# A change to a kernel

A Trainium2 kernel in Tile for eight cores. Each change is traced through the code before it is run; then its result is given, and at the end why.

## The inputs

From the reference program:

~~~python
D_MODEL = 1024
BATCH = 1
SEQ = 256
DEPTH = 2
CHUNK = 64
Q_BLOCK = 128
D_FF = 2816
NORM_EPS = 1e-6
A_HEADS = 4
A_QK_DIM = 64
A_V_DIM = 2 * A_QK_DIM
A_WIDTH = A_HEADS * A_V_DIM
A_COLS = 3 * A_WIDTH
B_HEAD_DIM = 64
B_WIDTH = D_MODEL - A_WIDTH
B_HEADS = B_WIDTH // B_HEAD_DIM
B_DECAY_RANK = 64
B_A_RANK = 64
B_GATE_RANK = 128
B_VRES_RANK = 32
B_LN_EPS = 64e-5
B_COLS = 3 * B_WIDTH + B_DECAY_RANK + B_A_RANK + B_GATE_RANK
B_SPLITS = [B_WIDTH, 2 * B_WIDTH, 3 * B_WIDTH, 3 * B_WIDTH + B_DECAY_RANK,
            3 * B_WIDTH + B_DECAY_RANK + B_A_RANK]
EVEN_IN = A_COLS + B_COLS
C_HEADS = 4
C_QK_DIM = D_MODEL // C_HEADS
C_V_DIM = 2 * C_QK_DIM
C_QK_WIDTH = C_HEADS * C_QK_DIM
C_V_WIDTH = C_HEADS * C_V_DIM
ODD_IN = 2 * C_QK_WIDTH + 2 * C_V_WIDTH
N_EVEN = (DEPTH + 1) // 2
N_ODD = DEPTH // 2
kernel_name = 'hybrid_diffattn_rwkv7_retention_macaron'
~~~

The reference program's inputs, by name, type and shape, before any split over the cores:

~~~text
x: bfloat16 [1, 256, 1024]
norms: bfloat16 [2, 6, 1024]
ffn_wgu: bfloat16 [2, 2, 1024, 5632]
ffn_wd: bfloat16 [2, 2, 2816, 1024]
even_w_in: bfloat16 [1, 1024, 3328]
even_w_out: bfloat16 [1, 1024, 1024]
diff_lam: bfloat16 [1, 4, 64]
diff_subln: bfloat16 [1, 128]
rwkv_mu: bfloat16 [1, 1792]
rwkv_vec: bfloat16 [1, 7, 512]
rwkv_w_up: bfloat16 [1, 64, 512]
rwkv_a_up: bfloat16 [1, 64, 512]
rwkv_g_up: bfloat16 [1, 128, 512]
rwkv_v0: bfloat16 [0, 512]
rwkv_v_down: bfloat16 [0, 512, 32]
rwkv_v_up: bfloat16 [0, 32, 512]
odd_w_in: bfloat16 [1, 1024, 6144]
odd_w_out: bfloat16 [1, 2048, 1024]
~~~

## The kernel

This version passes the check below. Parts that the changes do not touch are left out, as marked.

~~~python
import math
import numpy as np
import ml_dtypes
import concourse.bass as bass
import concourse.tile as tile
from concourse import mybir
BF = mybir.dt.bfloat16
F32 = mybir.dt.float32
I32 = mybir.dt.int32
A = mybir.AluOpType
AF = mybir.ActivationFunctionType
NR = 8
SEQ = 256
D = 1024
T = 128
KT = 8
# ... lines 17 to 29 left out
def _shared_consts():
    p = np.arange(128)
    ident = np.eye(128, dtype=np.float32)
    ones = np.full((128, 128), 1.0 / 1024, np.float32)
    blk64 = (p[:, None] // 64 == p[None, :] // 64).astype(np.float32)
    cent = ident - blk64 / 64
    strict_u = (p[:, None] < p[None, :]).astype(np.float32)
    incl_u = (p[:, None] <= p[None, :]).astype(np.float32)
    strict_l = strict_u.T
    blk16 = (p[:, None] // 16 == p[None, :] // 16).astype(np.float32)
    parts = [ident, ones, cent, strict_u, incl_u, ones * 2, strict_u * blk16, strict_l * blk16]
# ... lines 41 to 47 stand in the diff
    for c in range(NR):
# ... lines 49 to 63 stand in the diff
    def add(self, gen, ready):
        self.streams.append([gen, ready, None])
    def run(self):
        while self.streams:
            best = None
# ... lines 69 to 78 left out
            try:
                r = next(s[0])
# ... lines 81 to 83 left out
            if r[0] == "stop":
                self.events.setdefault("stopped", []).append(s)
                self.streams.remove(s)
            elif r[0] == "wait":
                s[2] = r[1]
            elif r[0] == "set":
                self.events[r[1]] = s[1] + r[2]
            elif r[0] == "spawn":
                self.add(r[1], s[1])
# ... lines 93 to 97 left out
class K:
    def __init__(self, tc, ins, outs):
        self.tc, self.nc, self.ins, self.outs = tc, tc.nc, ins, outs
    def wt(self, H, shape, dt, tag, bufs=1):
        return self.work.tile(shape, dt, tag=f"{tag}{H}", name=f"{tag}{H}", bufs=bufs)
    def pmm(self, H, dt=F32):
        return self.ps.tile([128, 512 if dt is F32 else 1024], dt, tag=f"mm{H}", name=f"mm{H}", bufs=2)
    def pst(self, H, dt=F32):
        return self.ps.tile([128, 512 if dt is F32 else 1024], dt, tag=f"st{H}", name=f"st{H}", bufs=1)
    def pat(self, H, dt=F32):
        return self.ps.tile([128, 512 if dt is F32 else 1024], dt, tag="at", name="at", bufs=1)
    def rsq(self, H, src, parts, n, eps, tag):
        nc = self.nc
        ln = self.wt(H, [128, n], F32, tag + "l")[0:parts, :]
        out = self.wt(H, [128, n], F32, tag + "o")[0:parts, :]
        if eps is None:
            nc.scalar.activation(ln, src, AF.Ln)
        else:
            nc.scalar.activation(ln, src, AF.Ln, bias=eps[0:parts, :])
        nc.scalar.activation(out, ln, AF.Exp, scale=-0.5)
        return out
    def sig_of(self, out, e):
        self.nc.scalar.activation(e, e, AF.Ln, bias=self.one1[0:e.shape[0], :])
        self.nc.scalar.activation(out, e, AF.Exp, scale=-1.0)
    def wdma(self, out, in_):
        i = self.nc.sync.dma_start(out=out, in_=in_)
        if self.paced is not None:
            if len(self.paced) >= 3:
                self.tc.add_manual_dep(
                    i.ins, self.paced[-3].ins.name,
                    mybir.DependencyInfo(mybir.DependencyClass.Sync, mybir.DependencyReason.DATA),
                    reason="pace weight loads")
            self.paced.append(i)
# ... lines 131 to 137 stand in the diff
        xo = C.tile([32, D], BF, name="xo")
        nc.sync.dma_start(out=xa[0][:], in_=ins["x"][0, 0:128, :])
        nc.scalar.dma_start(out=sc[:, 0:512], in_=shared[:, 0:512])
        nc.scalar.dma_start(out=nrow[:], in_=ins["norms"].rearrange("l i (k p) -> (l i k) p", p=128))
        nc.scalar.dma_start(out=xa[1][:], in_=ins["x"][0, 128:256, :])
        pid = nc.sync.partition_id()
        h = pid // 2
        m = pid % 2
        self.wgu, self.wd = {}, {}
        self.paced = None
        def ffn_gu(l, i, split):
            wg = W.tile([128, KT, 2 * FF], BF, tag="wgu", name=f"wgu{l}{i}", bufs=2)
            src = ins["ffn_wgu"]
            for k0 in range(0, KT, split):
                s = src[l, i, k0 * 128:(k0 + split) * 128, :].rearrange("(k p) (g c) -> p k g c", p=128, g=2)
                for g in range(2):
                    self.wdma(out=wg[:, k0:k0 + split, g * FF:(g + 1) * FF],
                                      in_=s[:, :, g, bass.ds(pid * FF, FF)])
            self.wgu[l, i] = wg
        def ffn_d(l, i):
            wd = W.tile([128, 3, D], BF, tag="wd", name=f"wd{l}{i}", bufs=2)
            s = ins["ffn_wd"]
            for j in range(2):
                self.wdma(out=wd[:, j, :], in_=s[l, i, j * 128:(j + 1) * 128, :])
            self.wdma(out=wd[0:96, 2, :], in_=s[l, i, 256:352, :])
            self.wd[l, i] = wd
        ffn_gu(0, 0, 2)
        for H in range(2):
            self.wdma(out=xo[16 * H:16 * H + 16, :], in_=ins["x"][0, bass.ds(pid * 16 + 128 * H, 16), :])
        ffn_d(0, 0)
        prow = C.tile([32, 128], BF, name="prow")
# ... lines 169 to 171 left out
        two = lambda ap, n: ap.unsqueeze(1).to_broadcast([n, 2, 64])
        for i in range(3):
            self.wdma(out=prow[i:i + 1, :].rearrange("o (a c) -> o a c", a=2),
                      in_=two(mu[0:1, bass.ds(512 * i + pid * 64, 64)], 1))
        self.wdma(out=prow[3:5, :], in_=mu[0:1, 1536:1792].rearrange("o (a c) -> (o a) c", a=2))
        self.wdma(out=prow[5:12, :].rearrange("o (a c) -> o a c", a=2), in_=two(ins["rwkv_vec"][0, :, :], 7))
        self.wdma(out=prow[12:13, 0:64], in_=ins["diff_subln"][0:1, bass.ds(m * 64, 64)])
        wup = C.tile([64, 64], BF, name="wup")
        aup = C.tile([128, 64], BF, name="aup")
        gup = C.tile([128, 64], BF, name="gup")
        self.wdma(out=wup[:], in_=ins["rwkv_w_up"][0])
# ... lines 183 to 192 stand in the diff
        self.paced = []
        self.wdma(out=sc[:, 512:1408], in_=shared[:, 512:1408])
        self.xin, self.xo, self.sc = xa, xo, sc
        self.ident = sc[:, 0:128]
        self.ones = sc[:, 128:256]
        self.cent = sc[:, 256:384]
        self.su_iu = sc[:, 384:640]
        self.su_sl16 = sc[:, 768:1024]
        self.off16 = sc[:, 1024:1152]
# ... lines 202 to 206 left out
        cols = [(576, None, 256), (448, 2048 + pid * 64, 64), (384, 1536 + pid * 64, 64), (512, 2560 + pid * 64, 64),
                (0, h * 128, 128), (128, 512 + h * 128, 128), (256, 1024 + pid * 64, 64),
                (320, 1024 + h * 128 + (1 - m) * 64, 64)]
        for dst, off, n in cols:
            s = src[0, :, 3072:3328] if off is None else src[0, :, bass.ds(off, n)]
            self.wdma(out=we[:, :, dst:dst + n], in_=s.rearrange("(k p) c -> p k c", p=128))
        self.we = we
        woe = W.tile([128, D], BF, name="woe")
        self.wdma(out=woe[0:64, :], in_=ins["even_w_out"][0, bass.ds(pid * 64, 64), :])
        self.wdma(out=woe[64:128, :], in_=ins["even_w_out"][0, bass.ds(512 + pid * 64, 64), :])
        self.woe = woe
        ffn_gu(0, 1, 2)
        ffn_d(0, 1)
        ffn_gu(1, 0, 2)
        ffn_d(1, 0)
# ... lines 222 to 227 stand in the diff
            self.wdma(out=wo[:, :, dst:dst + 256],
                              in_=src[0, :, bass.ds(off, 256)].rearrange("(k p) c -> p k c", p=128))
        self.wo = wo
        ffn_gu(1, 1, 2)
        ffn_d(1, 1)
    def prep_small(self):
        nc, C, W = self.nc, self.cp, self.work
        pt = self.pst(0, BF)
        nc.tensor.transpose(pt[:, 0:96], self.nrow[:], self.ident[0:96, 0:96])
        g = C.tile([128, 2, 6, KT], F32, name="g")
# ... lines 238 to 241 left out
    def prep_x(self):
        nc, C = self.nc, self.cp
        ptx = self.pst(1, BF)
        for k in range(KT):
            nc.tensor.transpose(ptx[:, k * 32:(k + 1) * 32], self.xo[:, k * 128:(k + 1) * 128], self.ident[0:32, 0:32])
        self.x, self.x2 = [], []
        for H in range(2):
            x = C.tile([128, KT, 16], F32, name=f"x{H}")
            nc.vector.tensor_copy(x[:], ptx[:, 0:256].rearrange("p (k t) -> p k t", k=KT)[:, :, H * 16:H * 16 + 16])
            self.x.append(x)
            x2 = C.tile([128, KT, 16], BF, name=f"x2{H}")
            nc.scalar.activation(x2[:], x[:], AF.Square)
            self.x2.append(x2)
    def prep_even(self):
        nc, C, W = self.nc, self.cp, self.work
        pt = self.pat(1, BF)
        nc.tensor.transpose(pt[:, 0:32], self.prow[:], self.ident[0:32, 0:32])
        pv = C.tile([128, 32], F32, name="pv")
        nc.vector.tensor_copy(pv[:], pt[:, 0:32])
        one_m = C.tile([128, 5], F32, name="one_m")
        nc.vector.tensor_scalar(one_m[:], pv[:, 0:5], -1.0, 1.0, A.mult, A.add)
        self.mu, self.one_m = pv, one_m
        v = lambda i: pv[:, 5 + i:6 + i]
        hw = C.tile([128, 4], F32, name="hw")
        nc.vector.tensor_scalar(hw[:, 0:2], pv[:, 5:7], -1.0, None, A.mult)
        nc.vector.tensor_scalar(hw[:, 2:3], v(3), -1.0, 1.0, A.mult, A.add)
        self.w0n, self.a0n, self.kaq = (hw[:, i:i + 1] for i in range(3))
        self.kk_g, self.ka, self.rk_g, self.lnw, self.lnb = v(2), v(3), v(4), v(5), v(6)
        sl = C.tile([64, 1], F32, name="sl")
        nc.vector.tensor_scalar(sl[:], pv[0:64, 12:13], 0.8, None, A.mult)
        self.subln = sl[:]
        lp = C.tile([1, 2, 64], F32, name="lp")
# ... lines 274 to 276 left out
        ls = C.tile([1, 2], F32, name="ls")
        nc.vector.reduce_sum(ls[:], lp[:], axis=mybir.AxisListType.X)
        nc.scalar.activation(ls[:], ls[:], AF.Exp)
        lam = C.tile([1, 1], F32, name="lam")
        nc.vector.scalar_tensor_tensor(lam[:], ls[:, 1:2], -1.0, ls[:, 0:1], A.mult, A.add)
        nc.vector.tensor_scalar(lam[:], lam[:], -1.0, -0.2, A.mult, A.add)
        onef = C.tile([1, 128], F32, name="onef")
# ... lines 284 to 286 left out
        nlam = C.tile([128, 1], F32, name="nlam")
        nc.vector.tensor_copy(nlam[:], pl[:, 0:1])
        self.nlam = nlam[:]
        self.zerof = C.tile([128, 128], F32, name="zerof")
        nc.vector.memset(self.zerof[:], 0.0)
    def first_h(self, H):
        nc = self.nc
        x = self.xin[H]
        sq = self.work.tile([128, D], BF, tag="junk", name="fsq")
        ss = self.wt(H, [128, 1], F32, "fss")
        nc.scalar.activation(sq[:], x[:], AF.Square, scale=1.0 / 32, accum_out=ss[:])
        rs = self.rsq(H, ss[:], 128, 1, self.eps6, "fr")
# ... lines 299 to 317 left out
    def out_proj(self, H, lhs_list, rhs_list, extra=None):
# ... lines 319 to 321 left out
        for hb in range(2):
            ps = self.pmm(H)
# ... lines 324 to 339 left out
    def exchange_rs(self, key, part, n=128):
# ... lines 341 to 344 left out
        inc = cc.remote_dma_broadcast_einops(lv, part[:], remote_sem=sem, rearrange="R p S f -> S p R f")
        cc.wait_inc(sem, inc, acquire=[land[:]])
        return lv
    def exchange_ag(self, key, src, n):
# ... lines 349 to 352 left out
        inc = cc.remote_dma_broadcast_einops(lv, src, remote_sem=sem, repeat="R p f -> S p R f")
        cc.wait_inc(sem, inc, acquire=[land[:]])
        return lv
    def reduce_norm(self, H, lv, gi, gnext, key, scale=None):
# ... lines 357 to 364 left out
        S = self.wt(H, [128, KT, 48], BF, "S48")
# ... lines 366 to 376 left out
        ps = self.pat(H)
        for k in range(KT):
            nc.tensor.matmul(ps[:, 0:n], lhsT=self.ones, rhs=S[:, k, 0:n], start=(k == 0), stop=(k == KT - 1))
        if gnext is not None:
            for k in range(KT):
                nc.tensor.matmul(ps[:, 48:64], lhsT=self.ones, rhs=self.x2[H][:, k, :], start=(k == 0), stop=(k == KT - 1))
        rs = self.rsq(H, ps[:, 0:16], 128, 16, self.eps6, "r1")
        rb = rs.unsqueeze(1).to_broadcast([128, KT, 16])
        if gnext is None:
            nc.vector.tensor_tensor(fg[:], fg[:], rb, A.mult)
            nc.vector.tensor_tensor(x[:], x[:], fg[:], A.add)
            yield (200, 700)
            return None
        v = self.wt(H, [128, 16], F32, "vss")
        nc.vector.tensor_tensor(v[:], rs, ps[:, 32:48], A.mult)
        nc.vector.tensor_tensor(v[:], v[:], ps[:, 16:32], A.add)
        nc.vector.tensor_tensor(v[:], v[:], rs, A.mult)
        nc.vector.tensor_tensor(v[:], v[:], ps[:, 48:64], A.add)
        rs2 = self.rsq(H, v[:], 128, 16, self.eps6, "r2")
        nc.vector.tensor_tensor(fg[:], fg[:], rb, A.mult)
        nc.vector.tensor_tensor(x[:], x[:], fg[:], A.add)
        xg = self.wt(H, [128, KT, 16], F32, "xg")
        gb2 = self.g[:, gnext[0], gnext[1], :].unsqueeze(2).to_broadcast([128, KT, 16])
        nc.vector.tensor_tensor(xg[:], x[:], gb2, A.mult)
        hs = self.wt(H, [128, 16, KT], BF, "hs")
        nc.vector.tensor_tensor(hs[:].rearrange("p t k -> p k t"), xg[:], rs2.unsqueeze(1).to_broadcast([128, KT, 16]), A.mult)
        nc.scalar.activation(self.x2[H][:], x[:], AF.Square)
        lv = self.exchange_ag(("a",) + key + (H,), hs[:].rearrange("p t k -> p (t k)"), 128)
# ... lines 405 to 407 left out
    def ffn(self, l, i, h, H):
        nc = self.nc
        wg, wd = self.wgu[l, i], self.wd[l, i]
        act = self.wt(H, [128, 3, T], BF, "act")
        s = self.wt(H, [128, 3, T], F32, "fs")
        bank = [self.pmm(H), self.pmm(H), self.pst(H)]
        reg = lambda n: bank[n // 2][:, (n % 2) * 128:(n % 2) * 128 + 128]
        def silu(sz, j0, j1, g):
            o = s[0:sz, j0:j1, :]
            nc.scalar.activation(o, g, AF.Exp, scale=-1.0)
            self.sig_of(o, o)
            nc.vector.tensor_tensor(o, o, g, A.mult)
        for n in range(6):
# ... lines 421 to 425 left out
            elif n == 3:
# ... lines 427 to 430 left out
            nc.vector.tensor_tensor(act[0:sz, j, :], s[0:sz, j, :], reg(3 + j)[0:sz, :], A.mult)
        part = yield from self.out_proj(H, [wd[0:sz, j, :] for j, sz in enumerate(FSZ)],
                                        [act[0:sz, j, :] for j, sz in enumerate(FSZ)])
        lv = self.exchange_rs(("r", l, 2 * i, H), part)
        yield (770, 2300)
# ... lines 436 to 508 stand in the diff
        c0, n = self.ZT[t]
        if n == 128:
            self.mmk(z[:, 1 + 128 * H:129 + 128 * H], self.we, c0, n, h)
        else:
            self.mmk(z[64 * H:64 * H + 64, 1:129], self.we, c0, n, h)
    def even_first(self, h):
        self.z = {"wa": self.pmm(0), "k": self.pmm(0)}
        rv = self.pmm(1)
        self.z["r"], self.z["v"] = rv[:, 0:129], rv[:, 256:385]
        self.z["g"] = self.pmm(1)
        for t in ("wa", "k", "r", "v", "g"):
            self.nc.vector.memset(self.z[t][0:self.ZT[t][1], 0:1], 0.0)
        for t in ("wa", "k", "r", "v", "g"):
            self.zproj(0, t, h)
# ... lines 523 to 614 stand in the diff
            nc.tensor.matmul(ps1[H][:, 0:256], lhsT=bk[hs, 0:128], rhs=ar[hs, :], start=True, stop=True)
            nc.tensor.matmul(ps1[H][:, 256:384], lhsT=ar[hs, 0:128], rhs=bk[hs, 0:128], start=True, stop=True)
        quad = lambda t: t.rearrange("p (h a t) -> p h a t", h=2, a=2)
# ... lines 618 to 626 stand in the diff
        vc = jt("vc", BF)
        X = jt("X", BF, 192)
# ... lines 629 to 635 stand in the diff
            pq = [self.pst(0), self.pst(1)]
# ... lines 637 to 672 stand in the diff
                nc.scalar.copy(P[:, H * 256:H * 256 + n], pp[H][:, 0:n])
        pp = [self.pst(0), self.pst(1)]
        for H in range(2):
            nc.tensor.matmul(pp[H][:, 0:128], lhsT=hh(To, H), rhs=hh(NM, H), start=True, stop=True)
            nc.tensor.matmul(pp[H][:, 128:256], lhsT=hh(NM, H), rhs=hh(To, H), start=True, stop=True)
        P = jt("UT", BF, 512, 2)
        evac(P, pp, 256)
        py1 = self.pmm(0)
        for H in range(2):
            nc.tensor.matmul(py1[:, cols[H]], lhsT=hh(NM, H), rhs=X[:, cols[H]], start=True, stop=True)
# ... lines 683 to 685 left out
        for lev in range(3):
            if lev < 2:
                p2 = [self.pst(0), self.pst(1)]
                for H in range(2):
                    P0, P1 = P[:, H * 256:H * 256 + 128], P[:, H * 256 + 128:H * 256 + 256]
                    nc.tensor.matmul(p2[H][:, 0:128], lhsT=P1, rhs=P0, start=True, stop=True)
                    if lev == 0:
                        nc.tensor.matmul(p2[H][:, 128:256], lhsT=P0, rhs=P1, start=True, stop=True)
            pyl = self.pmm(0)
            for H in range(2):
                nc.tensor.matmul(pyl[:, cols[H]], lhsT=P[:, H * 256:H * 256 + 128], rhs=y[:, cols[H]], start=True, stop=True)
            if lev < 2:
                P = jt("UT", BF, 512, 2)
                evac(P, p2, 256 if lev == 0 else 128)
            y2 = jt("ys", BF, 192, 2)
            if lev == 0:
                nc.vector.tensor_tensor(y2[:], y[:], pyl[:, 0:192], A.subtract)
            elif lev == 1:
                nc.vector.tensor_tensor(y2[:], y[:], pyl[:, 0:192], A.add)
# ... lines 705 to 711 stand in the diff
        nc.tensor.matmul(pst[64:128, 0:64], lhsT=bkt[:, 0:64], rhs=y[:, 0:64], start=False, stop=True)
        pQ = self.pst(0)
        nc.tensor.matmul(pQ[64:128, 0:128], lhsT=y[:, 128:192], rhs=hh(UR, 1), start=True, stop=True)
        S0 = jt("S0", BF, 64)
        nc.vector.tensor_scalar(S0[64:128, :], pst[64:128, 0:64], el[64:128, 0:1], None, A.mult)
        Q = jt("Q", BF)
        nc.vector.tensor_tensor(Q[64:128, :], pQ[64:128, 0:128], ar[64:128, 128:256], A.add)
        py = self.pmm(0)
        for H, hs in halves:
            nc.tensor.matmul(py[hs, 0:128], lhsT=vc[:, H * 64:H * 64 + 64], rhs=AR[:, H * 256 + 128:H * 256 + 256],
                             start=True, stop=False)
            nc.tensor.matmul(py[hs, 0:128], lhsT=y[:, H * 64:H * 64 + 64], rhs=hh(UR, H), start=False, stop=(H == 0))
# ... lines 724 to 726 left out
        nc.scalar.activation(sqy[:], py[:, 0:128], AF.Square)
# ... lines 728 to 732 left out
        rs = self.rsq("J", pv[:, 0:128], 128, T, self.eps5, "rv")
        nc.vector.tensor_tensor(yg[:], yg[:], rs, A.mult)
        for H, hs in halves:
            nc.vector.tensor_tensor(self.mixT[H][64:128, :], yg[hs, :], bonus[hs, :], A.add)
        yield (64, 1500)
# ... lines 738 to 744 stand in the diff
        nc.vector.tensor_mul(bonus[:], pb[:, 0:128], v[:])
        nc.gpsimd.tensor_scalar(bonus[:], bonus[:], self.lnb, None, A.add)
        yield
        ptb = self.pmm(1, BF)
        nc.tensor.transpose(ptb[:, 0:64], bk[0:64, 0:128], self.ident[0:64, 0:64])
        nc.tensor.transpose(ptb[:, 64:128], bk[0:64, 128:256], self.ident[0:64, 0:64])
        bkt = jt("bkt", BF)
        nc.scalar.copy(bkt[:], ptb[:, 0:128])
        el = jt("el", F32, 2)
        nc.scalar.activation(el[:, 0:1], bm[:, 1:2], AF.Exp)
        nc.gpsimd.tensor_copy(el[64:128, 1:2], ep[0:64, T:T + 1])
        nc.gpsimd.tensor_mul(el[64:128, 0:1], el[64:128, 0:1], el[64:128, 1:2])
        yield
        pg = self.ps.tile([128, 512], F32, tag="dm", name="pg", bufs=1)
        for H in range(2):
            nc.tensor.matmul(pg[64 * H:64 * H + 64, 0:128], lhsT=self.gup[:], rhs=sg[:, H * 128:H * 128 + 128],
                             start=True, stop=True)
        g = jt("gate")
        nc.scalar.copy(g[:], pg[:, 0:128])
# ... lines 764 to 766 left out
    def odd(self, H, h):
        nc, W, E = self.nc, self.work, self.ep
        wo = self.wo
        qk = E.tile([128, 4, T], BF, name=f"oqk{H}")
        ps = self.pmm(H)
        for c in range(4):
            self.mmk(ps[:, c * 128:(c + 1) * 128], wo, c * 128, 128, h)
            yield (520, 0)
        nc.scalar.copy(qk[:].rearrange("p c t -> p (c t)"), ps[:])
        psv = self.pmm(H)
        for k in range(KT):
            nc.tensor.matmul(psv[:, 0:256], lhsT=h(k), rhs=wo[:, k, 512:768], start=(k == 0), stop=(k == KT - 1))
        v = E.tile([128, 256], BF, name=f"ov{H}")
        nc.vector.tensor_copy(v[:], psv[:, 0:256])
        self.okT[H], self.ov[H] = qk, v
# ... lines 782 to 784 left out
        psg = self.pmm(H)
# ... lines 786 to 788 left out
        sg = self.wt(H, [128, 256], F32, "e0")
        nc.scalar.activation(sg[:], psg[:, 0:256], AF.Exp, scale=-1.0)
        self.sig_of(sg[:], sg[:])
        nc.vector.tensor_tensor(sg[:], sg[:], psg[:, 0:256], A.mult)
        nk = H + 1
        if H == 1:
            yield ("wait", "oqk0")
        pss = self.pmm(H)
        sd = self.wt(H, [128, 2, T], BF, "sd")
        for kb in range(nk):
            for d in range(2):
                nc.tensor.matmul(pss[:, kb * 128:(kb + 1) * 128], lhsT=self.okT[kb][:, 2 + d, :], rhs=qk[:, d, :],
                                 start=(d == 0), stop=(d == 1))
        for kb in range(nk):
# ... lines 803 to 805 left out
        py = self.pmm(H)
# ... lines 807 to 810 left out
        sq = self.wt(H, [128, 2, T], BF, "pT")
# ... lines 812 to 824 left out
    def odd_scale(self, H):
        def go(lv):
            nc = self.nc
            pp = self.pmm(H)
            for hh in range(4):
                for m in range(2):
                    nc.tensor.matmul(pp[:, hh * 128:(hh + 1) * 128], lhsT=self.ident, rhs=lv[:, 2 * hh + m, 0:128],
                                     start=(m == 0), stop=(m == 1))
            sv = lv[:, :, 128:144].rearrange("p (h m) t -> p h m t", m=2)
            sp = self.wt(H, [128, 4, 16], F32, "osp")
            nc.vector.tensor_tensor(sp[:], sv[:, :, 0, :], sv[:, :, 1, :], A.add)
            rs = self.rsq(H, sp[:].rearrange("p h t -> p (h t)"), 128, 64, self.eps6, "or")
            rsv = rs.rearrange("p (h t) -> p h t", h=4)
            o = self.wt(H, [128, 4, KT, 16], BF, "oscl")
            for h2 in range(2):
                nc.vector.tensor_tensor(
                    o[:, 2 * h2:2 * h2 + 2], pp[:, h2 * 256:(h2 + 1) * 256].rearrange("p (h k t) -> p h k t", h=2, k=KT),
# ... lines 842 to 844 left out
            for hh in range(4):
                nc.tensor.matmul(f[:, 0:128], lhsT=self.ident, rhs=o[:, hh, :, :].rearrange("p k t -> p (k t)"),
                                 start=(hh == 0), stop=(hh == 3))
            return f
        return go
    def finish(self, H):
        nc, W = self.nc, self.work
        x = self.x[H]
        xb = self.wt(H, [128, 16, KT], BF, "xb")
# ... lines 854 to 856 left out
        nc.tensor.transpose(pt[:, 0:128], xb[:].rearrange("p t k -> p (t k)"), self.ident[:])
        o = self.wt(H, [128, 128], BF, "ho")
# ... lines 859 to 862 left out
    def run(self):
        from contextlib import ExitStack
        tc, nc = self.tc, self.nc
        with ExitStack() as st:
# ... lines 867 to 869 left out
            self.ep = pool("e", 1)
# ... lines 871 to 873 left out
            self.ps = st.enter_context(tc.psum_pool(name="ps", bufs=1))
            self.lands = {}
            for l in range(2):
                for s in range(3):
                    for H in range(2):
                        n = NR * (144 if (l == 1 and s == 1) else 128)
                        self.lands["r", l, s, H] = self.lp.tile([128, n], BF, name=f"lr{l}{s}{H}")
                    for H in range(2):
                        self.lands["a", l, s, H] = self.lp.tile([128, NR * 128], BF, name=f"la{l}{s}{H}")
            outs = [t[:] for t in self.lands.values()]
            self.qA, self.hh = {}, {}
            self.kT, self.vA, self.okT, self.ov = {}, {}, {}, {}
            with tc.collective(replica_groups=[list(range(8))], shared_outs=outs, sems=24) as cc:
                self.cc = cc
                self.sems = list(cc.sems)
                cst = self.cp.tile([128, 3], F32, name="cst")
                for i, val in enumerate((1.0, 1e-6, 64e-5)):
                    nc.vector.memset(cst[:, i:i + 1], val)
                self.one1, self.eps6, self.eps5 = (cst[:, i:i + 1] for i in range(3))
# ... lines 893 to 895 left out
                self.mixT = [self.ep.tile([128, T], BF, name=f"mix{H}") for H in range(2)]
                cond = Conductor(self.keep_warm)
                self.dummy = self.ps.tile([128, 512], F32, tag="dm", name="dm", bufs=1)
                cond.add(self.main(0), 4500)
# ... lines 900 to 906 stand in the diff
                self.dummy = self.ps.tile([128, 512], F32, tag="dm", name="dm2", bufs=1)
                with tc.manual_schedule(engines=MANUAL):
                    cond.run()
    def even_mixer(self):
# ... lines 911 to 920 stand in the diff
        for H in range(2):
            gen = self.out_proj(H, [self.woe], [self.mixT[H][:]])
            while True:
                try:
                    next(gen)
                except StopIteration as e:
                    part = e.value
# ... lines 928 to 934 stand in the diff
        for l in range(2):
            lv = yield from self.ffn(l, 0, h, H)
            if l == 0 and H == 0:
                self.prep_x()
                self.prep_even()
            h = yield from self.reduce_norm(H, lv, (l, 1), (l, 2), (l, 0))
            if l == 0:
                self.hh[H] = h
# ... lines 943 to 954 left out
~~~

## The check

Each version is built for the chip and then run in the instruction-level simulator with its race detector on. The run must end, and the outputs must be finite and agree with the reference within bounds. A version can fail by a data race, a semaphore race, a deadlock, NaN or inf, wrong values, a read of memory that it has not written, or a refusal by the build. The simulator fills memory that was never written with NaN and refuses most reads of bytes that still belong to an earlier tile. Tile gives a tile its slot at its first write; tiles of one tag take their slots in the order in which the code first writes them, while other ready work may be reordered; a deadlock over slots is found when the kernel is built.

## Change 1, to the kernel above

~~~diff
--- before.py
+++ after.py
@@ -41,7 +41,8 @@
     parts += [strict_l * (1 - blk16), blk64, blk64 / 64]
     return np.concatenate(parts, axis=1).astype(ml_dtypes.bfloat16)
 def _core_consts():
-    out = np.zeros((NR, 128, 640), np.float32)
+    out = np.zeros((NR, 128, 256), np.float32)
+    sb = np.zeros((NR, 128, 384), np.float32)
     i = np.arange(SEQ, dtype=np.float64)
     dist = np.abs(i[:, None] - i[None, :])
     allowed = (i[None, :] // 64) <= (i[:, None] // 64)
@@ -49,15 +50,16 @@
         h = c // 2
         slope = 2.0 ** (-8.0 / 4 * (h + 1))
         bias = np.where(allowed, -slope * dist, -1.0e30)
-        out[c, :, 0:128] = bias[0:128, 0:128]
-        out[c, :, 128:384] = bias[128:256, :]
+        sb[c, :, 0:128] = bias[0:128, 0:128]
+        sb[c, :, 128:384] = bias[128:256, :]
         g = 1.0 - 2.0 ** (-5.0 - h)
         dm = np.where(allowed, np.exp(math.log(g) * dist), 0.0) / 16.0
-        out[c, :, 384:512] = dm[0:128, 0:128].T
-        out[c, :, 512:640] = dm[128:256, 0:128].T
-    return out
+        out[c, :, 0:128] = dm[0:128, 0:128].T
+        out[c, :, 128:256] = dm[128:256, 0:128].T
+    return out, sb.astype(ml_dtypes.bfloat16)
 FILL = 0.5
 MANUAL = {mybir.EngineType.PE}
+MANUAL3 = {mybir.EngineType.PE, mybir.EngineType.Activation, mybir.EngineType.DVE}
 class Conductor:
     def __init__(self, filler):
         self.streams, self.events, self.pe, self.filler = [], {}, 0.0, filler
@@ -131,7 +133,9 @@
     def load_all(self):
         nc, ins, W, C = self.nc, self.ins, self.wp, self.cp
         shared = nc.inline_tensor(_shared_consts(), name="shared_consts")
-        percore = nc.inline_tensor(_core_consts(), name="core_consts")
+        masks, sbias = _core_consts()
+        percore = nc.inline_tensor(masks, name="core_consts")
+        sbias = nc.inline_tensor(sbias, name="score_bias")
         xa = [self.work.tile([128, D], BF, tag="big", name=f"xin{H}", bufs=4) for H in range(2)]
         sc = C.tile([128, 1408], BF, name="sc")
         nrow = C.tile([96, 128], BF, name="nrow")
@@ -183,10 +187,11 @@
         self.wdma(out=aup[64:128, :], in_=ins["rwkv_a_up"][0])
         self.wdma(out=gup[:], in_=ins["rwkv_g_up"][0])
         self.wup, self.aup, self.gup = wup, aup, gup
-        pc = C.tile([128, 640], F32, name="pc")
-        self.wdma(out=pc[:], in_=percore[bass.ds(pid, 1), :, :].rearrange("o p c -> p (o c)"))
-        self.biasA, self.biasB = pc[:, 0:128], pc[:, 128:384]
-        self.dmask = [pc[:, 384:512], pc[:, 512:640]]
+        pb = C.tile([128, 384], BF, name="pb")
+        self.wdma(out=pb[:], in_=sbias[bass.ds(pid, 1), :, :].rearrange("o p c -> p (o c)"))
+        self.sbias = [pb[:, 0:128], pb[:, 128:384]]
+        pc = C.tile([128, 256], F32, name="pc")
+        self.dmask = [pc[:, 0:128], pc[:, 128:256]]
         lamr = C.tile([1, 256], BF, name="lamr")
         self.wdma(out=lamr[:], in_=ins["diff_lam"][0].rearrange("(o a) b -> o (a b)", o=1))
         self.nrow, self.prow, self.lamr = nrow, prow, lamr
@@ -222,6 +227,7 @@
         woo = W.tile([128, 2, D], BF, name="woo")
         self.wdma(out=woo[:], in_=ins["odd_w_out"][0].rearrange("(j p) c -> p j c", p=128))
         self.woo = woo
+        self.wdma(out=pc[:], in_=percore[bass.ds(pid, 1), :, :].rearrange("o p c -> p (o c)"))
         wo = W.tile([128, KT, 1024], BF, tag="win", name="wo")
         src = ins["odd_w_in"]
         for dst, off in ((0, h * 256), (256, 1024 + h * 256), (512, 2048 + pid * 256), (768, 4096 + pid * 256)):
@@ -436,73 +442,82 @@
         return lv
     def a_proj(self, H, h):
         nc, E, we = self.nc, self.ep, self.we
-        qk = E.tile([128, 2, T], BF, name=f"qk{H}")
-        v = E.tile([128, 128], BF, name=f"va{H}")
+        q = E.tile([128, T], BF, name=f"q{H}")
+        kv = E.tile([128, 2, T], BF, name=f"kv{H}")
         ps = self.pst(0) if H == 0 else self.ps.tile([128, 512], F32, tag="dm", name="ap", bufs=1)
         self.mmk(ps[:, 0:128], we, 0, 128, h)
-        yield (520, 0)
+        yield
         self.mmk(ps[:, 128:256], we, 128, 128, h)
-        yield (520, 0)
+        yield
         for k in range(KT):
             nc.tensor.matmul(ps[:, 256:384], lhsT=h(k), rhs=we[:, k, 256:384], start=(k == 0), stop=(k == KT - 1))
-        nc.scalar.copy(qk[:].rearrange("p a t -> p (a t)"), ps[:, 0:256])
-        nc.scalar.copy(v[:], ps[:, 256:384])
-        self.qA[H], self.kT[H], self.vA[H] = qk, qk[:, 1, :], v
-        yield (520, 500)
+        yield
+        nc.scalar.mul(q[:], ps[:, 0:128], 0.125)
+        nc.vector.tensor_copy(kv[:].rearrange("p a t -> p (a t)"), ps[:, 128:384])
+        self.qA[H], self.kT[H], self.vA[H] = q, kv[:, 0, :], kv[:, 1, :]
+        yield
     def a_core(self, H):
         nc = self.nc
-        qk = self.qA[H]
+        q = self.qA[H]
         nk = H + 1
-        bias = self.biasA if H == 0 else self.biasB
-        es, cs = [], []
+        n = nk * 128
         pscs = self.pat(H)
         for mp in range(2):
-            psc = pscs[:, mp * 256:mp * 256 + 256]
+            o = mp * 256
+            nc.tensor.matmul(pscs[:, o:o + n], lhsT=self.ident, rhs=self.sbias[H], start=True, stop=False)
             for kb in range(nk):
-                nc.tensor.matmul(psc[:, kb * 128:(kb + 1) * 128], lhsT=qk[64 * mp:64 * mp + 64, 0, :],
-                                 rhs=self.kT[kb][64 * mp:64 * mp + 64, :], start=True, stop=True)
-            s = self.wt(H, [128, 256], F32, "s")[:, 0:nk * 128]
-            nc.vector.scalar_tensor_tensor(s, psc[:, 0:nk * 128], 0.125, bias, A.mult, A.add)
-            mx = self.wt(H, [128, 1], F32, "mx")
-            nc.vector.reduce_max(mx[:], s, axis=mybir.AxisListType.X)
-            nmx = self.wt(H, [128, 1], F32, "nmx")
-            nc.vector.tensor_scalar(nmx[:], mx[:], -1.0, None, A.mult)
-            e = self.wt(H, [128, 256], F32, f"e{mp}")[:, 0:nk * 128]
-            sm = self.wt(H, [128, 1], F32, f"sm{mp}")
-            nc.scalar.activation(e, s, AF.Exp, bias=nmx[:], accum_out=sm[:])
-            rc = self.wt(H, [128, 1], F32, f"rc{mp}")
-            nc.vector.reciprocal(rc[:], sm[:])
+                nc.tensor.matmul(pscs[:, o + kb * 128:o + (kb + 1) * 128], lhsT=q[64 * mp:64 * mp + 64, :],
+                                 rhs=self.kT[kb][64 * mp:64 * mp + 64, :], start=False, stop=(kb == nk - 1))
+        yield
+        mx = self.wt(H, [128, 2], F32, "mx")
+        nc.vector.reduce_max(mx[:], pscs[:].rearrange("p (m k) -> p m k", m=2)[:, :, 0:n], axis=mybir.AxisListType.X)
+        nmx = self.wt(H, [128, 2], F32, "nmx")
+        nc.vector.tensor_scalar(nmx[:], mx[:], -1.0, None, A.mult)
+        yield
+        es = []
+        sm = self.wt(H, [128, 2], F32, "sm")
+        for mp in range(2):
+            e = self.wt(H, [128, 256], F32, f"e{mp}")[:, 0:n]
+            nc.scalar.activation(e, pscs[:, mp * 256:mp * 256 + n], AF.Exp, bias=nmx[:, mp:mp + 1], accum_out=sm[:, mp:mp + 1])
             es.append(e)
-            cs.append(rc)
-        yield (64 * 2 * nk, 3000)
-        nc.vector.tensor_scalar(cs[1][:], cs[1][:], self.nlam, None, A.mult)
-        t = self.wt(H, [128, 256], F32, "s")[:, 0:nk * 128]
-        nc.scalar.mul(t, es[1], cs[1][:])
-        p = self.wt(H, [128, 256], BF, "pp")[:, 0:nk * 128]
-        nc.vector.scalar_tensor_tensor(p, es[0], cs[0][:], t, A.mult, A.add)
+        yield
+        rc = self.wt(H, [128, 2], F32, "rc")
+        nc.vector.reciprocal(rc[:], sm[:])
+        nc.vector.tensor_scalar(rc[:, 1:2], rc[:, 1:2], self.nlam, None, A.mult)
+        yield
+        t = self.wt(H, [128, 256], F32, "s")[:, 0:n]
+        nc.scalar.mul(t, es[1], rc[:, 1:2])
+        yield
+        p = self.wt(H, [128, 256], BF, "pp")[:, 0:n]
+        nc.vector.scalar_tensor_tensor(p, es[0], rc[:, 0:1], t, A.mult, A.add)
+        yield
         ptp = self.pat(H, BF)
         for kb in range(nk):
             nc.tensor.transpose(ptp[:, kb * 128:(kb + 1) * 128], p[:, kb * 128:(kb + 1) * 128], self.ident[:])
-        pT = self.wt(H, [128, 256], BF, "pT")[:, 0:nk * 128]
-        nc.scalar.copy(pT, ptp[:, 0:nk * 128])
-        yield (64 * nk, 600)
+        yield
+        pT = self.wt(H, [128, 256], BF, "pT")[:, 0:n]
+        nc.scalar.copy(pT, ptp[:, 0:n])
+        yield
         po = self.pat(H)
         for kb in range(nk):
-            nc.tensor.matmul(po[:, 0:128], lhsT=pT[:, kb * 128:(kb + 1) * 128], rhs=self.vA[kb][:],
+            nc.tensor.matmul(po[:, 0:128], lhsT=pT[:, kb * 128:(kb + 1) * 128], rhs=self.vA[kb],
                              start=(kb == 0), stop=(kb == nk - 1))
+        yield
         sq = self.wt(H, [128, 128], BF, "asq")
         ss = self.wt(H, [128, 1], F32, "ass")
         nc.scalar.activation(sq[:], po[:, 0:128], AF.Square, scale=128 ** -0.5, accum_out=ss[:])
+        rs = self.rsq(H, ss[:], 128, 1, self.eps6, "ar")
         oa = self.wt(H, [128, 64], BF, "oa")
         nc.scalar.copy(oa[:], po[:, 0:64])
-        rs = self.rsq(H, ss[:], 128, 1, self.eps6, "ar")
+        yield
         dg = self.wt(H, [128, 128], BF, "dg")
         nc.vector.tensor_scalar(dg[:], self.ident[:], rs, None, A.mult)
-        yield (64 * nk, 2000)
+        yield
         pr = self.pat(H)
         nc.tensor.matmul(pr[0:64, 0:128], lhsT=oa[:], rhs=dg[:], start=True, stop=True)
+        yield
         nc.vector.tensor_scalar(self.mixT[H][0:64, :], pr[0:64, 0:128], self.subln, None, A.mult)
-        yield (64, 300)
+        yield
     ZT = {"wa": (576, 128), "k": (448, 64), "r": (384, 64), "v": (512, 64), "g": (704, 128)}
     def zproj(self, H, t, h):
         z = self.z[t]
@@ -523,92 +538,91 @@
             if t in "krv":
                 self.nc.vector.tensor_copy(self.z[t][64:128, 0:1], self.z[t][0:64, T:T + 1])
             yield (530, 0)
-    def shifted(self, t, i, n, out):
+    def shifted(self, t, i, n, out, on_act):
         nc, z = self.nc, self.z[t]
         za = self.wt("J", [128, n], F32, f"za{n}", 2)
-        nc.scalar.mul(za[:], z[:, 1:n + 1], self.one_m[:, i:i + 1])
+        if on_act:
+            nc.scalar.mul(za[:], z[:, 1:n + 1], self.one_m[:, i:i + 1])
+        else:
+            nc.vector.tensor_scalar(za[:], z[:, 1:n + 1], self.one_m[:, i:i + 1], None, A.mult)
         nc.vector.scalar_tensor_tensor(out[:], z[:, 0:n], self.mu[:, i:i + 1], za[:], A.mult, A.add)
         return out
     def even_b(self):
         nc, E = self.nc, self.ep
+        act = nc.scalar.activation
+        vec = nc.vector
         ct = EXPH
         h = self.hh[1]
         jt = lambda tag, dt=F32, n=T, bufs=1: self.wt("J", [128, n], dt, tag, bufs)
         halves = ((0, slice(0, 64)), (1, slice(64, 128)))
+        one = self.one1
         self.zproj(1, "wa", h)
-        xs = self.shifted("wa", 3, 256, jt("xs", BF, 256))
+        xs = self.shifted("wa", 3, 256, jt("xs", BF, 256), True)
+        self.zproj(1, "k", h)
+        k = self.shifted("k", 1, T, jt("k"), True)
         tw = jt("tw", BF, 256)
-        tf = jt("tf", F32, 256)
-        nc.scalar.activation(tf[0:64, :], xs[0:64, :], AF.Exp, scale=2.0)
-        self.sig_of(tf[0:64, :], tf[0:64, :])
-        nc.vector.tensor_scalar(tw[0:64, :], tf[0:64, :], -2.0, 1.0, A.mult, A.add)
-        yield (520, 0)
-        self.zproj(1, "k", h)
-        k = self.shifted("k", 1, T, jt("k"))
+        tf = jt("tf", F32, 256)[0:64, :]
+        act(tf, xs[0:64, :], AF.Exp, scale=2.0)
+        act(tf, tf, AF.Ln, bias=one[0:64, :])
+        act(tf, tf, AF.Exp, scale=-1.0)
         sq = jt("ksq", BF)
-        nc.scalar.activation(sq[:], k[:], AF.Square, scale=self.kk_g)
-        yield (520, 0)
+        act(sq[:], k[:], AF.Square, scale=self.kk_g)
         self.zproj(1, "r", h)
-        yield (520, 0)
         self.zproj(1, "v", h)
-        r = self.shifted("r", 0, T, jt("r"))
-        v = self.shifted("v", 2, T, jt("v"))
-        yield (520, 0)
-        pu = self.pmm(0)
-        for H, hs in halves:
-            nc.tensor.matmul(pu[hs, 0:128], lhsT=self.wup[:], rhs=tw[0:64, H * 128:H * 128 + 128], start=True, stop=True)
+        r = self.shifted("r", 0, T, jt("r"), False)
+        vec.tensor_scalar(tw[0:64, :], tf, -2.0, 1.0, A.mult, A.add)
+        v = self.shifted("v", 2, T, jt("v"), False)
+        vb = jt("vb", BF)
+        nc.gpsimd.tensor_copy(vb[:], v[:])
+        yield "z"
         pa = self.pst(1)
         for H, hs in halves:
             nc.tensor.matmul(pa[hs, 0:128], lhsT=self.aup[64:128, :], rhs=xs[64:128, H * 128:H * 128 + 128],
                              start=True, stop=True)
+        pu = self.pmm(0)
+        for H, hs in halves:
+            nc.tensor.matmul(pu[hs, 0:128], lhsT=self.wup[:], rhs=tw[0:64, H * 128:H * 128 + 128], start=True, stop=True)
         nc.tensor.matmul(pa[:, 128:256], lhsT=self.blk64, rhs=sq[:], start=True, stop=True)
-        th = jt("th")
-        nc.scalar.activation(th[:], pu[:, 0:128], AF.Exp, scale=-1.0, bias=self.w0n)
-        self.sig_of(th[:], th[:])
+        yield "up"
+        th, av, rm = jt("th"), jt("av"), jt("rm")
+        act(th[:], pu[:, 0:128], AF.Exp, scale=-1.0, bias=self.w0n)
+        vec.tensor_scalar(rm[:], pa[:, 128:256], 1e-24, None, A.max)
+        act(av[:], pa[:, 0:128], AF.Exp, scale=-1.0, bias=self.a0n)
+        act(th[:], th[:], AF.Ln, bias=one)
+        act(av[:], av[:], AF.Ln, bias=one)
+        yield "el0"
+        self.zproj(1, "g", h)
+        yield "g"
+        act(th[:], th[:], AF.Exp, scale=-1.0)
+        rnl = jt("rnl")
+        act(rnl[:], rm[:], AF.Ln)
         S = jt("S", F32, 1 + T)
         nc.gpsimd.memset(S[:, 0:1], 0.0)
-        nc.vector.tensor_tensor_scan(S[:, 1:T + 1], th[:], self.zerof[:], 0.0, A.add, A.add)
+        vec.tensor_tensor_scan(S[:, 1:T + 1], th[:], self.zerof[:], 0.0, A.add, A.add)
+        act(av[:], av[:], AF.Exp, scale=-1.0)
+        act(rnl[:], rnl[:], AF.Exp, scale=-0.5)
         bm = jt("bm", F32, 2)
-        nc.vector.tensor_scalar(bm[:, 0:1], S[:, 64:65], ct, None, A.mult)
-        nc.vector.tensor_scalar(bm[:, 1:2], S[:, 64:65], -ct, None, A.mult)
-        rm = jt("rm")
-        nc.vector.tensor_scalar(rm[:], pa[:, 128:256], 1e-24, None, A.max)
-        rn = self.rsq("J", rm[:], 128, T, None, "rn")
-        av = jt("av")
-        nc.scalar.activation(av[:], pa[:, 0:128], AF.Exp, scale=-1.0, bias=self.a0n)
-        self.sig_of(av[:], av[:])
-        ep = jt("ep", F32, 1 + T)
-        nc.scalar.activation(ep[:], S[:], AF.Exp, bias=bm[:, 0:1], scale=-ct)
-        en = jt("en")
-        nc.scalar.activation(en[:], S[:, 1:T + 1], AF.Exp, bias=bm[:, 1:2], scale=ct)
-        kk = jt("kk")
-        nc.vector.scalar_tensor_tensor(kk[:], k[:], self.kk_g, rn, A.mult, A.mult)
-        b = jt("b")
-        nc.vector.tensor_mul(b[:], kk[:], av[:])
-        ar = jt("ar", BF, 256)
-        bk = jt("bk", BF, 256)
-        nc.vector.tensor_mul(ar[:, 0:128], kk[:], ep[:, 0:T])
-        nc.vector.tensor_mul(bk[:, 0:128], b[:], en[:])
-        nc.vector.tensor_mul(ar[:, 128:256], r[:], ep[:, 1:T + 1])
-        kf = jt("kf")
+        vec.tensor_scalar(bm[:, 0:1], S[:, 64:65], ct, None, A.mult)
+        vec.tensor_scalar(bm[:, 1:2], S[:, 64:65], -ct, None, A.mult)
+        kk, b = jt("kk"), jt("b")
+        vec.scalar_tensor_tensor(kk[:], k[:], self.kk_g, rnl[:], A.mult, A.mult)
+        ep, en = jt("ep", F32, 1 + T), jt("en")
+        act(ep[:], S[:], AF.Exp, bias=bm[:, 0:1], scale=-ct)
+        act(en[:], S[:, 1:T + 1], AF.Exp, bias=bm[:, 1:2], scale=ct)
+        vec.tensor_mul(b[:], kk[:], av[:])
+        ar, bk = jt("ar", BF, 256), jt("bk", BF, 256)
+        vec.tensor_mul(ar[:, 0:128], kk[:], ep[:, 0:T])
+        vec.tensor_mul(ar[:, 128:256], r[:], ep[:, 1:T + 1])
+        vec.tensor_mul(bk[:, 0:128], b[:], en[:])
+        rr, kf, kp = jt("rr"), jt("kf"), jt("kp")
+        nc.gpsimd.tensor_scalar(rr[:], r[:], self.rk_g, None, A.mult)
         nc.gpsimd.tensor_scalar(kf[:], av[:], self.ka, self.kaq, A.mult, A.add)
-        kp = jt("kp")
         nc.gpsimd.tensor_mul(kp[:], k[:], kf[:])
-        nc.vector.tensor_mul(bk[:, 128:256], kp[:], en[:])
+        vec.tensor_mul(bk[:, 128:256], kp[:], en[:])
         rk = jt("rk", BF)
-        rr = jt("rr")
-        nc.gpsimd.tensor_scalar(rr[:], r[:], self.rk_g, None, A.mult)
         nc.gpsimd.tensor_mul(rk[:], rr[:], kp[:])
-        vb = jt("vb", BF)
-        nc.gpsimd.tensor_copy(vb[:], v[:])
-        yield (300, 0)
-        self.zproj(1, "g", h)
-        xg = self.shifted("g", 4, 256, jt("xg", F32, 256))
-        sg = jt("sg", BF, 256)
-        nc.scalar.activation(xg[:], xg[:], AF.Exp, scale=-1.0)
-        self.sig_of(sg[:], xg[:])
-        yield (520, 3000)
-        self.jb = bk, ep, bm, rk, v, sg
+        yield "el1"
+        self.jb = bk, ep, bm, rk, v
         ps1, ps2 = [self.pmm(0), self.pmm(1)], [None, None]
         UT = jt("UT", BF, 512, 2)
         for H, hs in halves:
@@ -618,9 +632,6 @@
         m16 = self.su_sl16.rearrange("p (a t) -> p a t", a=2)
         for H in range(2):
             nc.vector.tensor_tensor(quad(UT[:])[:, H], ps1[H][:].rearrange("p (a t) -> p a t", a=4)[:, 0:4:2, :], m16, A.mult)
-        for H, hs in halves:
-            ps2[H] = self.pmm(H)
-            nc.tensor.matmul(ps2[H][:, 0:256], lhsT=bk[hs, 128:256], rhs=ar[hs, :], start=True, stop=True)
         NM = jt("NM", BF, 256, 2)
         To, UR = jt("To", BF, 256), jt("UR", BF, 256)
         AR = jt("AR", BF, 512)
@@ -629,7 +640,8 @@
         hh = lambda t, H, n=128: t[:, H * n:(H + 1) * n]
         ib = self.ident.unsqueeze(1).to_broadcast([128, 2, 128])
         two = lambda t: t.rearrange("p (h t) -> p h t", h=2)
-        yield (300, 700)
+        vec.tensor_tensor(two(NM[:]), ib, quad(UT[:])[:, :, 0, :], A.subtract)
+        yield "ps1"
         for step in range(3):
             U = lambda H: UT[:, H * 256:H * 256 + 128]
             Tt = lambda H: UT[:, H * 256 + 128:H * 256 + 256]
@@ -637,36 +649,39 @@
             for H in range(2):
                 nc.tensor.matmul(pq[H][:, 0:128], lhsT=Tt(H), rhs=U(H), start=True, stop=True)
                 nc.tensor.matmul(pq[H][:, 128:256], lhsT=U(H), rhs=Tt(H), start=True, stop=True)
-            if step == 0:
-                nc.vector.tensor_tensor(two(NM[:]), ib, quad(UT[:])[:, :, 0, :], A.subtract)
-                for H in range(2):
-                    nc.vector.tensor_mul(hh(AR, H, 256), ps2[H][:, 0:256], self.su_iu)
-                for H in range(2):
-                    nc.vector.tensor_mul(hh(To, H), ps1[H][:, 256:384], self.off16)
-                for H in range(2):
-                    nc.vector.tensor_mul(hh(UR, H), ps1[H][:, 128:256], self.su_iu[:, 128:256])
             UT = jt("UT", BF, 512, 2)
             for H in range(2):
                 nc.scalar.copy(hh(UT, H, 256), pq[H][:, 0:256])
-            yield (260, 600)
+            if step == 0:
+                for H, hs in halves:
+                    ps2[H] = self.pmm(H)
+                    nc.tensor.matmul(ps2[H][:, 0:256], lhsT=bk[hs, 128:256], rhs=ar[hs, :], start=True, stop=True)
+                for H in range(2):
+                    vec.tensor_mul(hh(To, H), ps1[H][:, 256:384], self.off16)
+                vec.tensor_mul(hh(AR, 0, 256), ps2[0][:, 0:256], self.su_iu)
+            elif step == 1:
+                pvc = self.pmm(0)
+                nc.tensor.matmul(pvc[:, 0:128], lhsT=vb[:], rhs=self.cent, start=True, stop=True)
+                nc.scalar.copy(vc[:], pvc[:, 0:128])
+            yield "sq"
             pn = self.ps.tile([128, 512], F32, tag="dm", name="pn", bufs=1)
             for H in range(2):
                 nc.tensor.matmul(hh(pn, H), lhsT=UT[:, H * 256 + 128:H * 256 + 256], rhs=hh(NM, H), start=True, stop=True)
             NM2 = jt("NM", BF, 256, 2)
-            nc.vector.tensor_tensor(NM2[:], pn[:, 0:256], NM[:], A.add)
+            vec.tensor_tensor(NM2[:], pn[:, 0:256], NM[:], A.add)
             NM = NM2
             if step == 0:
-                pvc = self.pmm(0)
-                nc.tensor.matmul(pvc[:, 0:128], lhsT=vb[:], rhs=self.cent, start=True, stop=True)
-                nc.scalar.copy(vc[:], pvc[:, 0:128])
+                vec.tensor_mul(hh(AR, 1, 256), ps2[1][:, 0:256], self.su_iu)
+                for H in range(2):
+                    vec.tensor_mul(hh(UR, H), ps1[H][:, 128:256], self.su_iu[:, 128:256])
             elif step == 1:
                 px = self.pmm(1)
                 for H in range(2):
                     nc.tensor.matmul(px[:, H * 64:H * 64 + 64], lhsT=AR[:, H * 256:H * 256 + 128], rhs=vc[:, H * 64:H * 64 + 64],
                                      start=True, stop=True)
                 nc.tensor.matmul(px[:, 128:192], lhsT=ar[64:128, 0:128], rhs=self.ident[64:128, 64:128], start=True, stop=True)
-                nc.vector.tensor_copy(X[:], px[:, 0:192])
-        yield (130, 400)
+                vec.tensor_copy(X[:], px[:, 0:192])
+            yield "nm"
         cols = (slice(0, 64), slice(64, 192))
         def evac(P, pp, n):
             for H in range(2):
@@ -705,7 +720,7 @@
             else:
                 nc.vector.scalar_tensor_tensor(y2[:], pyl[:, 0:192], -1.0, y[:], A.mult, A.subtract)
             y = y2
-            yield (400 if lev < 2 else 130, 400)
+            yield f"lev{lev}"
         bkt, el, g, bonus = self.jx
         pst = self.pmm(1)
         nc.tensor.matmul(pst[64:128, 0:64], lhsT=bkt[:, 64:128], rhs=vc[:, 0:64], start=True, stop=False)
@@ -738,7 +753,13 @@
     def even_extra(self):
         nc = self.nc
         jt = lambda tag, dt=F32, n=T, bufs=1: self.wt("J", [128, n], dt, tag, bufs)
-        bk, ep, bm, rk, v, sg = self.jb
+        bk, ep, bm, rk, v = self.jb
+        xg = self.shifted("g", 4, 256, jt("xg", F32, 256), True)
+        yield "xg"
+        sg = jt("sg", BF, 256)
+        nc.scalar.activation(xg[:], xg[:], AF.Exp, scale=-1.0)
+        self.sig_of(sg[:], xg[:])
+        yield "sg"
         pb = self.pmm(1)
         nc.tensor.matmul(pb[:, 0:128], lhsT=self.blk64, rhs=rk[:], start=True, stop=True)
         bonus = jt("bonus")
@@ -900,7 +921,7 @@
                 cond.add(self.main(1), 7000)
                 with tc.manual_schedule(engines=MANUAL):
                     cond.run()
-                with tc.manual_schedule(engines=MANUAL):
+                with tc.manual_schedule(engines=MANUAL3):
                     self.even_mixer()
                 for n, st in enumerate(sorted(cond.events.pop("stopped"), key=lambda st: st[1])):
                     cond.add(st[0], cond.pe + 2300 + 600 * n)
@@ -911,10 +932,17 @@
         b, x = self.even_b(), self.even_extra()
         a = [self.a_proj(0, self.hh[0]), self.a_proj(1, self.hh[1])]
         c = [self.a_core(0), self.a_core(1)]
-        order = [b, b, b, b, a[0], b, b, a[0], a[0], c[0], a[1], a[1], a[1],
-                 b, b, b, c[1], c[0], b, b, c[0], b, x, c[0], b, x, c[1], b, x, c[1], b, c[1], b, b, b]
+        a0, a1, c0, c1 = a[0], a[1], c[0], c[1]
+        order = [(b, "z"), a0, a0, (b, "up"), a0, (b, "el0"), a0, (b, "g"), a1, a1, c0, a1, (b, "el1"), c0, (b, "ps1"), c0,
+                 (b, "sq"), c0, (x, "xg"), a1, (b, "nm"), c0, (b, "sq"), c0, c1, (b, "nm"), c0, c1, c0, (x, "sg"), (b, "sq"), c0,
+                 (b, "nm"), c1, c0, b, c1, c0, c0, (b, "lev0"), c1, c0, x, c1, (b, "lev1"), x, c1, (b, "lev2"), c1, x, c1,
+                 b, c1, b, c1, c1, b, c1]
         for gen in order:
-            next(gen)
+            if isinstance(gen, tuple):
+                gen, name = gen
+                assert next(gen) == name
+            else:
+                next(gen)
         for gen in a + c + [b, x]:
             assert next(gen, None) is None
         self.even_lv = []
@@ -928,7 +956,7 @@
                     break
             self.even_lv.append(self.exchange_rs(("r", 0, 1, H), part))
     def keep_warm(self, gap):
-        for _ in range(int(gap * FILL / 230)):
+        for _ in range(int((gap - 400) * FILL / 230) if gap > 400 else 0):
             self.nc.tensor.matmul(self.dummy[:], lhsT=self.ident, rhs=self.sc[:, 0:512], start=True, stop=True)
     def main(self, H):
         h = yield from self.first_h(H)
~~~

### Trace

1. Diff inventory.
   - `_core_consts`: returns an f32 array `[8,128,256]` of masks and a bf16 array `[8,128,384]` of biases.
   - `MANUAL3`: adds Activation and DVE to the manually ordered engines.
   - `load_all`: new tile `pb`, `pc` cut to 256 columns, the `pc` load moved behind `woo`.
   - `a_proj`: tiles `q` and `kv`, with 0.125 folded into `q`.
   - `a_core`: bias added by a matmul in PSUM tag `at`, cut into many yields.
   - `shifted`: ACT or DVE choice.
   - `even_b`: reordered, named yields, `ps2`, `pvc` and `AR` moved.
   - `even_extra`: takes over `xg` and `sg`.
   - `even_mixer`: new `order`, under `MANUAL3`.
   - `keep_warm`: fewer fillers.

2. Constants. Do the columns still match? `dmask` is `pc[:, 0:128]` and `pc[:, 128:256]`, as `out` is filled. `sbias[0]` is 128 wide and `sbias[1]` is 256 wide, matching `sb`. The bias is a power of two times an integer of at most 255, which bf16's eight significant bits hold exactly; -1e30 only rounds. In `nc.inline_tensor(sbias, ...)` the array is evaluated before the name is rebound. `pc` is loaded in `load_all` by a tracked DMA, before the odd layer reads it. SBUF use falls: 2560 bytes per partition become 768 + 1024.

3. Score accumulation. For H=1, mp=0, the bias matmul writes columns 0:256 with `start=True`; then kb=0 and kb=1 add with `start=False`. For mp=1 the `start=True` at column 256 clears the bits of the whole bank (PSUM page of the Trainium skill), but group mp=0 has had its last matmul by then. lhsT and rhs both start at partition `64*mp`. The values agree with the old `0.125*psc + bias`.

4. Named yields against `order`. `even_b` gives z, up, el0, g, el1, ps1, then sq/nm three times, and `order` asks for those names in that sequence. A bare `b` comes before lev0, so a yield must stand in the left-out lines 683 to 685. The old list has 18 `b`; the printed old yields give 15, leaving three hidden ones: that one and two after lev2, which fits the three bare `b` at the end. `a0` and `a1` appear four times each, with four yields each. `c0` and `c1` appear 13 times each, with 13 yields each. `x` is advanced by xg, sg and three bare steps; the last of these precedes the `b` that reads `self.jx`.

5. Tag `mm1`, two buffers. At the start they hold `rv` and z "g". `ps1[1]` takes the `rv` slot once `shifted("v")` has read it. `ps2[1]`, first written in the first "sq", needs the "g" slot, whose readers are in `(x, "xg")`, later in `order`. Can that close a cycle? PE stops at the H=1 matmul of `ps2`. Before it, PE has issued the `pq` matmuls and `ps2[0]`, so ACT's `UT` copies and DVE's `To` and `AR` half 0 can finish. `c0` step 4 is DVE work on `sm`. Then ACT and DVE reach `shifted("g")`, which needs only `zproj(1,"g")`, already issued. The slot frees and PE continues: late, but no cycle.

6. Tag `mm0`: `pu` takes the "wa" slot, `ps1[0]` the "k" slot, `ps2[0]` follows `pu`, and `pvc` follows `ps2[0]`, whose last read (`AR` half 0) is emitted in the first "sq". Tag `dm`: `ap` is emptied by the fourth `a1`, directly before the first "nm" writes `pn`. Both are in order.

7. Tag `at`: `pat` returns `self.ps.tile(..., tag="at", name="at", bufs=1)` for either H, so both cores share one bank. The steps of `a_core` are: 1 scores; 2 `reduce_max` and `nmx`; 3 Exp on ACT; 4 `rc`; 5 `t`; 6 `p`; 7 transposes into `ptp = self.pat(H, BF)`; 8 `nc.scalar.copy(pT, ...)`; 9 `po`; 10 to 13 the rest. Numbering the middle of `order`:
   - c0 step 6, **c1 step 1**, nm, **c0 step 7**, c1 step 2, **c0 step 8**, sg, sq, c0 step 9, nm, **c1 step 3**.

8. Who owns the `at` slot there? c0's scores were last read by c0 step 3, so c1 step 1 gets the slot freely. Next in the tag is c0's `ptp`, first written by PE in c0 step 7. It needs c1's `pscs` released, meaning after all its readers: `reduce_max` in c1 step 2 and `nc.scalar.activation(e, pscs[...], AF.Exp, ...)` in c1 step 3.

9. Could those readers run early? `reduce_max` on DVE can: nothing between it and c1 step 1 on DVE waits for c0 step 7. The Exp is on ACT, now in `MANUAL3`, and the code emits c0 step 8, `nc.scalar.copy(pT, ptp[:, 0:n])`, ahead of it. That copy reads `ptp`, so it waits for the transposes of c0 step 7. The cycle is:
   - PE transposes (c0 step 7) wait for the `at` slot, held by c1's scores.
   - The slot waits for ACT's Exp in c1 step 3.
   - That Exp stands behind ACT's `pT` copy of c0 step 8 in the manual order.
   - The `pT` copy waits for the PE transposes.

10. Is there an escape? Reordering ACT would need Activation out of the manual set, and the change puts it in. A second buffer would help, but the tag has `bufs=1`, and mm0 ×2, mm1 ×2, st0, st1, at and dm already fill the eight banks. Swapping the tag's order is excluded, since tiles of one tag are first written in code order. In the old code c1's scores were consumed into `s` within the same step, so this hold did not arise.

11. Remaining places. `jb` packs and unpacks five names. `tw` is written on DVE from `tf` before the "up" matmul. GpSimd reads only SBUF tiles. `shifted` on DVE takes one PSUM tensor and a pointer scalar. The `keep_warm` edit only lowers a count.

12. Weighing. Numbers and operand rules hold up. The `at` cycle follows from printed lines and does not depend on timing, provided manual scheduling keeps ACT in code order, which is what naming that engine is for. The slot cycle should be met when the kernel is built, before any value is computed. The forecast is a deadlock.

Verdict before the run: it deadlocks (chance of passing: 5 in 100).

### Result

The version deadlocked.

~~~text
concourse.bass_interp.DeadlockException: Deadlock detected!
Tile wgu11_239 (needed by I-240, InstDMACopy from kernel.py::125) is waiting for a slot of tag 'wgu' of pool 'w' (bufs=2); all of that tag's slots are held by wgu01_205, wgu10_218.
Tile at_990 (needed by I-991, InstMatmult from kernel.py::496) is waiting for a slot of tag 'at' (without tag= or offset=, a tile's tag is its name) of pool 'ps' (bufs=1); all of that tag's slots are held by at_973.
If the tiles on a line above must be live at the same time, raise bufs= for their tag or give some of them another tag.
Core 0, ins I-241, InstDMACopy from kernel.py::125 deadlocked waiting for instruction I-240, InstDMACopy from kernel.py::125 to start in instruction I-241
Core 0, ins I-242, InstDMACopy from kernel.py::125 deadlocked waiting for instruction I-241, InstDMACopy from kernel.py::125 to start in instruction I-242
Core 0, ins I-246, InstDMACopy from kernel.py::125 deadlocked waiting for instruction I-245, InstDMACopy from concourse/kernel
~~~

## Why change 1 failed

Another version passed the same check. Against the failing version:

~~~diff
--- before.py
+++ after.py
@@ -442,7 +442,7 @@
         return lv
     def a_proj(self, H, h):
         nc, E, we = self.nc, self.ep, self.we
-        q = E.tile([128, T], BF, name=f"q{H}")
+        q = self.qA[H]
         kv = E.tile([128, 2, T], BF, name=f"kv{H}")
         ps = self.pst(0) if H == 0 else self.ps.tile([128, 512], F32, tag="dm", name="ap", bufs=1)
         self.mmk(ps[:, 0:128], we, 0, 128, h)
@@ -452,22 +452,24 @@
         for k in range(KT):
             nc.tensor.matmul(ps[:, 256:384], lhsT=h(k), rhs=we[:, k, 256:384], start=(k == 0), stop=(k == KT - 1))
         yield
-        nc.scalar.mul(q[:], ps[:, 0:128], 0.125)
+        for mp in range(2):
+            ms = slice(64 * mp, 64 * mp + 64)
+            nc.scalar.mul(q[ms, mp, :], ps[ms, 0:128], 0.125)
         nc.vector.tensor_copy(kv[:].rearrange("p a t -> p (a t)"), ps[:, 128:384])
-        self.qA[H], self.kT[H], self.vA[H] = q, kv[:, 0, :], kv[:, 1, :]
+        self.kT[H], self.vA[H] = kv[:, 0, :], kv[:, 1, :]
         yield
     def a_core(self, H):
         nc = self.nc
         q = self.qA[H]
         nk = H + 1
         n = nk * 128
-        pscs = self.pat(H)
+        pscs = self.pat(H) if H == 0 else self.pmm(1)
         for mp in range(2):
             o = mp * 256
             nc.tensor.matmul(pscs[:, o:o + n], lhsT=self.ident, rhs=self.sbias[H], start=True, stop=False)
             for kb in range(nk):
-                nc.tensor.matmul(pscs[:, o + kb * 128:o + (kb + 1) * 128], lhsT=q[64 * mp:64 * mp + 64, :],
-                                 rhs=self.kT[kb][64 * mp:64 * mp + 64, :], start=False, stop=(kb == nk - 1))
+                nc.tensor.matmul(pscs[:, o + kb * 128:o + (kb + 1) * 128], lhsT=q[:, mp, :],
+                                 rhs=self.kT[kb], start=False, stop=(kb == nk - 1))
         yield
         mx = self.wt(H, [128, 2], F32, "mx")
         nc.vector.reduce_max(mx[:], pscs[:].rearrange("p (m k) -> p m k", m=2)[:, :, 0:n], axis=mybir.AxisListType.X)
@@ -903,6 +905,10 @@
                         self.lands["a", l, s, H] = self.lp.tile([128, NR * 128], BF, name=f"la{l}{s}{H}")
             outs = [t[:] for t in self.lands.values()]
             self.qA, self.hh = {}, {}
+            for H in range(2):
+                q = self.ep.tile([128, 2, T], BF, name=f"q{H}")
+                nc.gpsimd.memset(q[:], 0.0)
+                self.qA[H] = q
             self.kT, self.vA, self.okT, self.ov = {}, {}, {}, {}
             with tc.collective(replica_groups=[list(range(8))], shared_outs=outs, sems=24) as cc:
                 self.cc = cc
~~~

The deciding rule comes from the code and the message: tag `at` has one slot (`bufs=1`, shared by both H), and a tile keeps it until it has had its last use.

In `order`, c1's first step falls between c0's sixth and seventh. c1's `pscs = self.pat(H)` therefore takes `at` after c0's Exp has read c0's scores. c0's seventh step then first writes `ptp`, which needs that slot. The slot is freed only by c1's third step, `nc.scalar.activation(e, pscs[...], AF.Exp, ...)`. `MANUAL3` keeps ACT in code order, so that Exp stands behind c0's eighth step, `nc.scalar.copy(pT, ptp[:, 0:n])`, which reads the transposes that are waiting.

Counting down the diff puts kernel.py::496 on `nc.tensor.transpose(ptp...`. So at_990 is likely c0's `ptp` and at_973 c1's `pscs`. The wgu11 line is likely a consequence: the holders' readers are never reached.

`pscs = self.pat(H) if H == 0 else self.pmm(1)` takes c1's scores off `at`, a cure. In the earlier passing kernel c1's scores went into `s` within their own step, before c0's `ptp`, and only PE was manual.

On a chip. The build stops while the instructions are being ordered, so no program exists and nothing reaches a chip.

The trace in hindsight. Steps 7 to 9 decided it: the message shows the transpose at kernel.py::496 waiting for `at`, as step 9's cycle says, and recounting `order` gives 13 steps for each core with c1 step 1 before c0 step 7 and c1 step 3 after c0 step 8. Step 10's bank sum of eight holds. Step 4 leaned on left-out lines for its three hidden yields; its 18 against 15 recounts. Step 12's doubt, whether manual scheduling holds ACT in code order, is settled by the stop. Steps 5 and 6 are not contradicted: the message names no `mm` or `dm` tile. The `wgu` line was not foreseen, but follows from the same stop.

To carry over. When a change interleaves two generators that share a one-buffer tag and also fixes another engine's order, list for each new tile of the tag the last reader of the tile before it, and check that this reader does not stand, on its own engine, behind work that needs the new tile.
